# A change to a kernel

A Trainium2 kernel in Tile. Each change is traced through the code before it is run; then its result is given, and at the end why.

## The inputs

From the reference program:

~~~python
D_MODEL = 1024
BATCH = 1
SEQ = 512
DEPTH = 1
EPS = 1e-6
A_GROUPS = 8
A_GROUP_DIM = D_MODEL // A_GROUPS
A_WIDTH = A_GROUPS * A_GROUP_DIM
CHUNK = 128
B_HEADS = 8
B_HEAD_DIM = D_MODEL // 16
B_V_DIM = 2 * B_HEAD_DIM
QK_WIDTH = B_HEADS * 2 * B_HEAD_DIM
B_WIDTH = B_HEADS * B_V_DIM
Q_BLOCK = 128
IN_COLS = 2 * A_WIDTH + 2 * QK_WIDTH + B_WIDTH
N_GROUPS = 4
EXPERTS_PER_GROUP = 8
N_EXPERTS = N_GROUPS * EXPERTS_PER_GROUP
TOP_K = 2
D_EXPERT = D_MODEL // 4
MOE_BLOCK = 128
CHUNK_2 = 64
SB_BLOCK = 128
DN_HEADS = 4
DN_DK = 128
DN_DV = 128
DN_CONV = 4
SB_HEADS = 8
SB_DH = 64
DN_WIDTH = DN_HEADS * DN_DV
SB_WIDTH = SB_HEADS * SB_DH
N_BRANCH = 2
A_QKV1 = 2 * DN_HEADS * DN_DK + DN_WIDTH
A_Z1 = A_QKV1 + DN_WIDTH
A_B1 = A_Z1 + DN_HEADS
A_A1 = A_B1 + DN_HEADS
B_QKV1 = A_A1 + 3 * SB_WIDTH
B_Z1 = B_QKV1 + SB_WIDTH
G1 = B_Z1 + N_BRANCH * D_MODEL
PROJ_WIDTH = G1
_drawn_inputs = setup_inputs
def setup_inputs(seed=0):
    out = dict(first_inputs(seed))
    for name, value in second_inputs(seed + 1).items():
        if name != "x":
            out[name + "_2"] = value
    return out
def setup_inputs(seed=0):
    import zlib
    import numpy as np
    out = dict(_drawn_inputs(seed))
    spreads = {}
    factors = {'v_norm_g': 3.841,
     'b_s': 3.051,
     'q_norm_g': 4.395,
     'k_norm_g': 2.943,
     'lambda_k1': 5.281,
     'lambda_q2': 5.657,
     'sub_norm_g': 4.047,
     'b_gate': 3.865,
     'b_rg': 6.009,
     'b_re': 4.889,
     'norm_gain_2': 5.877,
     'b_gate_2': 8.0,
     'dn_out_gain_2': 8.0,
     'sb_q_gain_2': 8.0,
     'sb_k_gain_2': 8.0}
    for name, (base, spread) in spreads.items():
        noise = np.random.default_rng([zlib.crc32(name.encode()), seed]).standard_normal(out[name].shape)
        drawn = base * np.exp(spread * noise) if base else spread * noise
        out[name] = __import__('jax').numpy.asarray(drawn.astype(out[name].dtype))
    for name, factor in factors.items():
        out[name] = (out[name] * factor).astype(out[name].dtype)
    return out
~~~

## The kernel

This version passes the check below. Parts that the changes do not touch are left out, as marked.

~~~python
import math
from contextlib import ExitStack, contextmanager, nullcontext
import concourse.bass as bass
import concourse.tile as tile
from concourse import mybir
from concourse._compat import with_exitstack
from concourse.masks import make_identity
F = mybir.dt.float32
R = mybir.dt.float32r
I32 = mybir.dt.int32
BF = mybir.dt.bfloat16
AF = mybir.ActivationFunctionType
# ... lines 13 to 15 left out
P = 128
# ... lines 17 to 23 left out
    K.tc.cur_priority = value
    yield
    K.tc.cur_priority = old
def rsqrt_newton(K, out, src, scale, n, tag):
# ... lines 28 to 31 left out
    eng.tensor_scalar(v, src, scale, EPS, op0=OP.mult, op1=OP.add)
# ... lines 33 to 35 left out
    for it in range(3):
        eng.scalar_tensor_tensor(t, y, -0.5, y, op0=OP.mult, op1=OP.mult)
        eng.tensor_mul(t, t, v)
        last = eng.scalar_tensor_tensor(out if it == 2 else y, t, 1.5, y, op0=OP.add, op1=OP.mult)
    return last
def split_scaled(K, H, L, src, gain):
    K.nc.scalar.activation(H, src, AF.Copy, scale=gain)
    return K.nc.vector.scalar_tensor_tensor(L, src, gain, H.bitcast(F), op0=OP.mult, op1=OP.subtract)
def split_plain(K, H, L, src, eng=None):
    with K.tc.issue_after(K.h_after.ins) if K.h_after is not None else nullcontext():
        K.last_h = K.nc.scalar.copy(H, src)
    return (eng or K.nc.vector).tensor_sub(L, src, H.bitcast(F))
def load_w(K, W, n0, width, nk, name, hook=None):
    parts = []
    for q in range(0, nk, 4):
        raw = K.wp.tile([P, 4, width], F, name=f"raw_{name}_{q}", tag="raw", bufs=K.nraw)
        with K.tc.issue_after(K.load_after.ins) if K.load_after is not None else nullcontext():
            K.nc.sync.dma_start(raw, W[q * P:(q + 4) * P, n0:n0 + width].rearrange("(c p) n -> p c n", p=P))
        parts.append(raw)
        if q == 0 and hook is not None:
            hook()
    return parts
def dense(K, xs, W, n0, nk, evac, name, stationary="x", width=512, hook=None):
    nc = K.nc
    raws = load_w(K, W, n0, width, nk, name, hook)
    acc = [K.psd.tile([P, 512], F, name=f"acc_{name}_{t}", tag="acc") for t in range(4)]
    for k in range(0, nk, 2):
        wH = K.wp.tile([P, 2, width], R, name=f"wH_{name}_{k}", tag="wH", bufs=K.nwh)
        wL = K.wp.tile([P, 2, width], R, name=f"wL_{name}_{k}", tag="wL", bufs=K.nwh)
        split_plain(K, wH, wL, raws[k // 4][:, k % 4:k % 4 + 2], nc.gpsimd if k // 2 in K.pool_split else None)
        for kk in range(2):
            d = k + kk
            H, L = xs(d)
            for t in range(4):
                ts = slice(t * P, t * P + P)
                s, e = d == 0, d == nk - 1
                if stationary == "x":
                    nc.tensor.matmul(acc[t][:, :width], H[:, ts], wH[:, kk], start=s, stop=False)
                    nc.tensor.matmul(acc[t][:, :width], H[:, ts], wL[:, kk], start=False, stop=False)
                    nc.tensor.matmul(acc[t][:, :width], L[:, ts], wH[:, kk], start=False, stop=e)
                else:
                    nc.tensor.matmul(acc[t], wH[:, kk, ts], H, start=s, stop=False)
                    nc.tensor.matmul(acc[t], wH[:, kk, ts], L, start=False, stop=False)
                    nc.tensor.matmul(acc[t], wL[:, kk, ts], H, start=False, stop=e)
    for t in range(4):
        evac(t, acc[t])
def transpose_x(K, x, rcol, gcol, hs, name):
    nc = K.nc
    src = [K.t8.tile([P, 4, 512], F, name=f"xn_{name}{n}", tag="t8") for n in range(2)]
# ... lines 85 to 87 left out
    for d in range(8):
        ps = K.psb.tile([P, 512], F, name=f"psT_{name}_{d}", tag="b", bufs=3)
        for t in range(4):
            nc.tensor.transpose(ps[:, t * P:t * P + P], src[d // 4][:, t, (d % 4) * P:(d % 4) * P + P], K.ident)
        H, L = hs(d)
        split_scaled(K, H, L, ps, gcol[:, d:d + 1])
def row_rms(K, src, out, name, both=False, big=None):
    nc = K.nc
    ss = K.sm.tile([P, 4, 2], F, name=f"ss_{name}", tag="ss")
    for t in range(4):
        for half in range(2):
            if big is not None:
                junk = big[:, t]
            else:
                junk = K.sp.tile([P, 512], F, name=f"junk_{name}_{half}_{t}", tag=("junk", "jo")[half if both else 0],
                                 bufs=(2, 1)[half if both else 0])
            if both and half:
                nc.vector.tensor_tensor_reduce(out=junk, in0=src[half][:, t], in1=src[half][:, t], op0=OP.mult, op1=OP.add,
                                               scale=1.0, scalar=0.0, accum_out=ss[:, t, half:half + 1])
# ... lines 107 to 121 left out
        K.c_off[key] = (cols, off)
# ... lines 123 to 127 left out
    K.ident = K.cp.tile([P, P], F, name="ident")
    make_identity(K.nc, K.ident)
    K.c_off = {}
# ... lines 131 to 133 left out
    K.cc = colf
# ... lines 135 to 159 left out
    for j, nm in enumerate(("lambda_q1", "lambda_k1", "lambda_q2", "lambda_k2")):
# ... lines 161 to 166 left out
    K.alog = K.cp.tile([P, 2, 4], F, name="alog")
    for j, nm in enumerate(("a_log_2", "dt_bias_2")):
# ... lines 169 to 173 left out
def first_attention(K, I, hs, filler):
# ... lines 175 to 177 left out
    def load_half(hh):
        tok = {}
        ssq = {}
        for nm, n0 in (("q", 2048), ("k", 3072)):
            T = K.t8.tile([P, 4, 512], F, name=f"{nm}tok{hh}", tag="t8")
# ... lines 183 to 188 left out
            K.pool_split = (0, 1) if (nm, hh) == ("q", 0) else ()
# ... lines 190 to 199 left out
        V = K.t8.tile([P, 4, 512], F, name=f"vtok{hh}", tag="t8")
# ... lines 201 to 207 left out
    def scores(hh, j, Q, Kt):
        h = 4 * hh + j
        cs = slice(j * P, j * P + P)
        qk = K.t8r.tile([P, 4, 512], R, name=f"qkT{h}", tag="t8r")
        for i, (src, g) in enumerate(((Q, "gq"), (Kt, "gk"))):
            ps = K.psb.tile([P, 512], F, name=f"psqk{h}_{i}", tag="b", bufs=3)
# ... lines 214 to 222 left out
        for b in range(4):
            Ln = P * (b + 1)
            bs = slice(b * P, b * P + P)
            pss = [K.psb.tile([P, 512], F, name=f"pss{h}_{b}_{c}", tag="b", bufs=3) for c in range(2)]
# ... lines 227 to 230 left out
            for c in range(2):
                nc.vector.tensor_tensor_reduce(
                    out=s[:, c, offs[b]:offs[b] + Ln], in0=pss[c][:, :Ln], in1=bias[:, 512 - Ln:],
                    op0=OP.add, op1=OP.max, scale=1.0, scalar=-3.0e38, accum_out=mx[:, b, c:c + 1])
# ... lines 235 to 244 left out
    def mix(st, V, O):
        h, cs, s, rec, coef, offs = st
        pso = K.psb.tile([P, 4, P], F, name=f"pso{h}", tag="ob", bufs=1)
        for b in range(4):
# ... lines 249 to 251 left out
            pst = K.psb.tile([P, 4, P], F, name=f"psaT{h}_{b}", tag="b", bufs=3)
            for kb in range(b + 1):
                nc.tensor.transpose(pst[:, kb], s[:, 0, offs[b] + kb * P:offs[b] + kb * P + P], K.ident)
            aT = K.sp.tile([P, 4, P], F, name=f"aT{h}_{b}", tag="aT", bufs=2)
# ... lines 256 to 273 left out
    def yb_half(hh, O):
        H = K.t8.tile([P, 4, 512], R, name=f"ybH{hh}", tag="t8")
        L = K.t8.tile([P, 4, 512], R, name=f"ybL{hh}", tag="t8")
# ... lines 277 to 284 left out
    for hh in range(2):
        p0 = K.tc.cur_priority
        with prio(K, p0 + 10000):
            nxt = load_half(1) if hh == 0 else filler()
        if True:
            O = K.t8.tile([P, 4, 512], F, name=f"otok{hh}", tag="t8")
# ... lines 291 to 298 left out
        K.tc.cur_priority = p0 + 20000
        tok = nxt
    return halves, nxt
def gate_values(K, I, hs):
    nc = K.nc
    Vs = []
    for n in range(2):
        V = K.t8.tile([P, 4, 512], F, name=f"va{n}", tag="t8")
# ... lines 307 to 320 left out
def gating(K, I, hs, Vs):
# ... lines 322 to 334 left out
    for n in range(2):
# ... lines 336 to 344 left out
        H = K.t8.tile([P, 4, 512], R, name=f"yaH{n}", tag="t8")
        L = K.t8.tile([P, 4, 512], R, name=f"yaL{n}", tag="t8")
        def evu(t, acc):
            nc.vector.tensor_mul(z[:, t], acc, z[:, t])
            split_plain(K, H[:, t], L[:, t], z[:, t])
# ... lines 350 to 352 left out
def gate_unit(K, hs, Wg, g0, bkey, n, br, pool, tag):
    nc = K.nc
    g = pool.tile([P, 4, 512], F, name=f"g_{bkey}{br}{n}", tag=tag)
    def evg(t, acc):
        with after(K):
            nc.scalar.activation(g[:, t], acc, AF.Tanh, bias=K.cc(bkey, 8 * br + 4 * n + t), scale=0.5)
# ... lines 359 to 370 left out
def split_merged(K, ms, bkey):
    out = []
    for n in range(2):
        H = K.t8.tile([P, 4, 512], R, name=f"mH_{bkey}{n}", tag="t8")
        L = K.t8.tile([P, 4, 512], R, name=f"mL_{bkey}{n}", tag="t8")
        for t in range(0, 4, 2):
            split_plain(K, H[:, t:t + 2], L[:, t:t + 2], ms[n][:, t:t + 2])
# ... lines 378 to 381 left out
def first_block(K, I, dbg):
# ... lines 383 to 385 left out
    for half in range(2):
        t = K.t8.tile([P, 4, 512], F, name=f"x{half}", tag="t8")
# ... lines 388 to 391 left out
    K.alibi = alibi(K)
# ... lines 393 to 395 left out
    for half in range(2):
        h.append((K.t8.tile([P, 4, 512], R, name=f"hH{half}", tag="t8"),
                  K.t8.tile([P, 4, 512], R, name=f"hL{half}", tag="t8")))
# ... lines 399 to 413 left out
def out_and_logits(K, I, m, xr):
    nc = K.nc
    wr = K.cp.tile([P, 8, 36], F, name="wr")
    K.br = K.cp.tile([P, 36], F, name="br")
    with K.tc.issue_after(K.sq_last.ins) if m is not None else nullcontext():
# ... lines 419 to 424 left out
    K.g2b = gg[:, 0]
    nc.scalar.dma_start(K.g2b, I["norm2_g"].to_broadcast((P, 1024)))
    G2 = K.t8r.tile([P, 2, 1024], F, name="G2", tag="t8r")
    K.Gs = [G2[:, 0], G2[:, 1], gg[:, 1]]
    for G in K.Gs:
        nc.gpsimd.memset(G, 0.0)
    K.h2d = K.dp.tile([512, 1024], F, name="x1d")
    K.ss2 = K.sm.tile([P, 4, 2], F, name="ss_n2")
    K.pre = {}
    def prefetch(e):
        K.pre[e] = moe_weights(K, I, e)
    x1, K.lgh = [], []
    for n in range(2):
        xo = K.t8.tile([P, 4, 512], F, name=f"x1_{n}", tag="t8")
        nc.gpsimd.dma_start(xo, xr[:, :, 512 * n:512 * n + 512])
        if m is not None:
# ... lines 441 to 443 left out
        if n:
            if m is None:
# ... lines 446 to 470 left out
        for t in range(4):
            if n:
                with K.tc.issue_after(rdone.ins):
# ... lines 474 to 476 left out
        K.lgh = lgh
# ... lines 478 to 489 left out
    K.slot = K.cp.tile([P, P], F, name="slot")
    V.tensor_copy(K.slot, it[:, 0])
    K.pj = K.cp.tile([P, 9], F, name="pj")
    V.tensor_copy(K.pj, it[:, 1, 0:9])
    pf = K.pj[:, 0:1]
    K.mh = K.cp.tile([P, 2], F, name="mh")
    V.tensor_scalar(K.mh[:, 0:1], pf, 64.0, None, op0=OP.is_lt)
    V.tensor_scalar(K.mh[:, 1:2], pf, 64.0, None, op0=OP.is_ge)
    K.Cb = K.cp.tile([P, 4, 16, 11], BF, name="Cb")
# ... lines 499 to 501 left out
    K.ustr = K.cp.tile([P, 2, P], BF, name="ustr")
    V.tensor_sub(K.ustr[:, 0], K.uinc, K.ident)
    V.tensor_copy(K.ustr[:, 1], K.ones)
    K.JJ = K.cp.tile([P, 64], F, name="JJ")
    V.tensor_add(K.JJ, K.ident[:, 0:64], K.ident[:, 64:128])
def router(K):
# ... lines 508 to 511 left out
    def tmp(*shape):
# ... lines 513 to 520 left out
        elif len(shape) == 3:
# ... lines 522 to 554 left out
    pre = K.sm.tile([P, 5, 32], BF, name="precount")
    V.memset(pre[:, 0], 0.0)
    for t in range(4):
        V.tensor_add(pre[:, t + 1], pre[:, t], M[:, t])
    psp = K.psb.tile([P, 5, 32], F, name="pspos", tag="b", bufs=3)
    nc.tensor.matmul(psp[:, 0:4], K.ustr[:, 0], M[:, 0:4], start=True, stop=False)
    nc.tensor.matmul(psp[:, 0:4], K.ustr[:, 1], pre[:, 0:4], start=False, stop=True)
    nc.tensor.matmul(psp[:, 4], K.ustr[:, 1], pre[:, 4], start=True, stop=True)
    K.posm = K.cp.tile([P, 4, 32], F, name="posm")
# ... lines 564 to 566 left out
    def parts(src, out, n, eng):
        for i in range(3):
            eng.tensor_copy(out(i), src if n is None else bc(src.unsqueeze(2), (4, n)))
            if i < 2:
                eng.tensor_sub(src, src, out(i) if n is None else out(i)[:, :, 0])
    rp = tmp(4)
    nc.gpsimd.tensor_copy(rp, r2)
    parts(rp, lambda i: K.Cb[:, :, :, 2 + i], 16, nc.gpsimd)
    K.gi = K.cp.tile([P, 16], I32, name="gi")
    K.rs = K.cp.tile([P, 16], F, name="rslot")
    K.cs = K.cp.tile([P, 16], F, name="cslot")
    K.rd = K.cp.tile([P, 2, 16], F, name="rdup")
    def dispatch(k0, nk, c0, c1):
        nco = c1 - c0
        psd = K.psb.tile([P, nk, nco], F, name=f"psdisp{k0}_{c0}", tag="b", bufs=3)
        for k in range(k0, k0 + nk):
            D = one_hot(K, k)
            for t in range(4):
                nc.tensor.matmul(psd[:, k - k0], D[:, t].rearrange("p a b -> p (a b)"), K.Cb[:, t, k, c0:c1],
                                 start=(t == 0), stop=(t == 3))
        sb = K.sm.tile([P, nk, nco], F, name=f"sbd{k0}_{c0}")
        last = V.tensor_copy(sb, psd)
        ks = slice(k0, k0 + nk)
        if c0 == 0:
            last = slot_index(K, sb, K.gi[:, ks], K.rs[:, ks], nk, f"{k0}")
            dup_rows(K, K.rd[:, :, ks], K.rs[:, ks], f"{k0}")
        if c1 == 11:
            w = K.sm.tile([P, nk, 2], F, name=f"sw{k0}")
            V.tensor_reduce(w, sb[:, :, 5 - c0:11 - c0].rearrange("p k (j i) -> p k j i", i=3), axis=AX.X, op=OP.add)
            V.tensor_scalar(w[:, :, 0], w[:, :, 0], K.mh[:, 0:1], None, op0=OP.mult)
            V.scalar_tensor_tensor(K.cs[:, ks], w[:, :, 1], K.mh[:, 1:2], w[:, :, 0], op0=OP.mult, op1=OP.add)
        return last
    K.dispatch = dispatch
    done = dispatch(0, 2, 0, 5).ins
    mxc = tmp(1)
    with K.tc.issue_after(done):
        V.tensor_reduce(mxc, psp[:, 4], axis=AX.X, op=OP.max)
    K.mxi = K.cp.tile([P, 1], I32, name="mxi")
    V.tensor_copy(K.mxi, mxc)
    K.ce = K.cp.tile([P, 4, 32], F, name="ce")
    def weights():
        eg = tmp(4, 4)
        V.tensor_sub(eg, lg[:, :, 0:4], bc(gm, (4, 4)))
        nc.scalar.activation(eg, eg, AF.Exp)
        gate = tmp(4)
        V.tensor_reduce(gate, eg, axis=AX.X, op=OP.add)
        V.reciprocal(gate, gate)
        d12, e2 = tmp(4, 4), tmp(4)
        V.tensor_sub(d12, m2, m1)
        V.tensor_mul(d12, d12, og)
        V.tensor_reduce(e2, d12, axis=AX.X, op=OP.add)
        nc.scalar.activation(e2, e2, AF.Exp)
        den = tmp(4)
        V.tensor_scalar_add(den, e2, 1.0)
        V.reciprocal(den, den)
        cw = tmp(2, 4)
        V.tensor_mul(cw[:, 0], gate, den)
        V.tensor_mul(cw[:, 1], cw[:, 0], e2)
        c2 = tmp(4, 32)
        for i, (o, E) in enumerate(((K.ce, E1), (c2, E2))):
            V.tensor_mul(o, E.rearrange("p t g e -> p t (g e)"), bc(cw[:, i].unsqueeze(2), (4, 32)))
        V.tensor_add(K.ce, K.ce, c2)
        V.tensor_copy(c2, K.ce)
        parts(c2.rearrange("p t (k j) -> p t k j", j=2), lambda i: K.Cb[:, :, :, 5 + i:11:3], None, V)
    K.weights = weights
def one_hot(K, k):
    D = K.sp.tile([P, 4, 2, 64], BF, name=f"D{k}", tag="junk", bufs=2)
    K.nc.vector.tensor_tensor(D, K.posm[:, :, 2 * k:2 * k + 2].unsqueeze(3).to_broadcast((P, 4, 2, 64)),
                              K.slot[:, 0:64].unsqueeze(1).unsqueeze(1).to_broadcast((P, 4, 2, 64)), op=OP.is_equal)
    return D
def slot_index(K, sb, gi, rs, nk, nm):
    V = K.nc.vector
    f = K.sm.tile([P, nk], F, name=f"sidx{nm}")
    V.scalar_tensor_tensor(f, sb[:, :, 1], 128.0, sb[:, :, 0], op0=OP.mult, op1=OP.add)
    V.tensor_scalar(f, f, 1.0, 4096.0, op0=OP.mult, op1=OP.add)
    last = V.tensor_copy(gi, f)
    V.tensor_add(rs, sb[:, :, 2], sb[:, :, 3])
    V.tensor_add(rs, rs, sb[:, :, 4])
    return last
def dup_rows(K, rd, rs, nm):
    nc = K.nc
    ps = K.psb.tile([P, 2, rs.shape[1]], F, name=f"psrd{nm}", tag="b", bufs=3)
    for j in range(2):
        for h in range(2):
# ... lines 651 to 656 stand in the diff
        def src(w):
            return I[w][0][bass.ds(e, 1)].rearrange("o a b -> (o a) b")
        nm = "d"
    else:
        def src(w):
            return I[w][0][e]
        nm = str(e)
    w13 = []
    for q in range(2):
        t = K.t8.tile([P, 4, 512], F, name=f"w13_{nm}_{q}", tag="t8")
        for j, w in enumerate(("w1", "w3")):
            nc.sync.dma_start(t[:, :, 256 * j:256 * j + 256],
                              src(w)[512 * q:512 * q + 512, :].rearrange("(p c) n -> p c n", p=P))
        w13.append(t)
    if dyn or e == 2:
        w2 = K.wp.tile([P, 2, 1024], F, name=f"w2_{nm}", tag="raw", bufs=K.nraw)
    else:
        w2 = K.t8.tile([P, 2, 1024], F, name=f"w2_{nm}", tag="t8")
    nc.sync.dma_start(w2, src("w2").rearrange("(c p) n -> p c n", p=P))
    return w13, w2
def gather_rows(K, G, idx):
    K.nc.gpsimd.indirect_dma_start(out=G, out_offset=None, in_=K.h2d[:, :],
                                   in_offset=bass.IndirectOffsetOnAxis(ap=idx, axis=0),
                                   bounds_check=511, oob_is_err=False)
def pack_rows(K, G, nm):
    nc = K.nc
    S = K.sp.tile([P, 8, 2, 2, 64], R, name=f"S{nm}", tag="s", bufs=2)
    for q in range(2):
        ps = K.psb.tile([P, 4, 2, 64], F, name=f"psG{nm}{q}", tag="b", bufs=3)
        for d in range(4):
            nc.tensor.transpose(ps[:, d].rearrange("p a b -> p (a b)"), G[:, 512 * q + d:512 * q + 512:4], K.ident)
        H, L = S[:, 4 * q:4 * q + 4, :, 0], S[:, 4 * q:4 * q + 4, :, 1]
# ... lines 689 to 721 stand in the diff
        th = K.sp.tile([P, 2, 64], F, name=f"th{nm}{j}", tag="th", bufs=2)
        nc.scalar.activation(th, pm[:, 0:2], AF.Tanh, scale=0.5)
        hid = K.sp.tile([P, 2, 64], F, name=f"hid{nm}{j}", tag="hid", bufs=2)
        nc.vector.scalar_tensor_tensor(th, th, 1.0, pm[:, 0:2], op0=OP.add, op1=OP.mult)
        nc.vector.scalar_tensor_tensor(hid, th, 0.5, pm[:, 2:4], op0=OP.mult, op1=OP.mult)
        out.append(hid)
    return out
def expert_out(K, po, j, hid, w2):
    for n in range(2):
        for f in range(2):
            K.nc.tensor.matmul(po[n][64 * j:64 * j + 64], hid[:, f], w2[:, f, 512 * n:512 * n + 512],
                               start=(f == 0), stop=(f == 1), tile_position=(0, 64 * j))
def slot_map(K, D, nm):
    nc = K.nc
    ps = K.psb.tile([P, 512], BF, name=f"psD{nm}", tag="b", bufs=3)
    for t in range(4):
        nc.tensor.transpose(ps[:, t * P:t * P + P], D[:, t].rearrange("p a b -> p (a b)"), K.negm[:, 0])
    DT = K.sp.tile([P, 512], R, name=f"DT{nm}", tag="jo", bufs=1)
    nc.scalar.copy(DT, ps)
    return DT
def split_out(K, po, cs, nm):
    H, L = (K.sp.tile([P, 2, 512], R, name=f"Y{c}{nm}", tag="aT", bufs=2) for c in "HL")
    for n in range(2):
        split_scaled(K, H[:, n], L[:, n], po[n], cs)
    return H, L
def combine(K, H, L, DT, x, nm, out=None):
    nc = K.nc
    out = x if out is None else out
    for t in range(4):
        for n in range(2):
            acc = K.psb.tile([P, 512], F, name=f"psc{nm}{t}{n}", tag=("b", "ob")[n], bufs=(3, 1)[n])
# ... lines 753 to 762 stand in the diff
    for j in range(2):
        expert_out(K, po, j, hid[j], w[j][1])
    return po
def moe(K, I, x1):
    nc, tc = K.nc, K.tc
    pre = K.pre
    pre[2] = moe_weights(K, I, 2)
    router(K)
    for k in range(2):
        gather_rows(K, K.Gs[k], K.gi[:, k:k + 1])
    K.weights()
    overflow(K, I, K.Gs[2], x1)
    Ss, DTs = {}, {}
    def pack(k):
        Ss[k] = pack_rows(K, K.Gs[k % 3], str(k))
        if 0 < k < 13:
            gather_rows(K, K.Gs[k % 3], K.gi[:, k + 3:k + 4])
# ... lines 780 to 787 stand in the diff
                    K.dispatch(2, 4, 0, 11)
                    for g in (2, 3):
                        gather_rows(K, K.Gs[g % 3], K.gi[:, g:g + 1])
                    K.dispatch(0, 2, 5, 11)
                elif k < 3:
                    K.dispatch(1 + 5 * k, 5, 0, 11)
            else:
# ... lines 795 to 801 stand in the diff
        else:
            x2 = [K.t8.tile([P, 4, 512], F, name=f"x2_{n}", tag="t8") for n in range(2)]
            combine(K, H, L, DTs[k], x1, f"{k}", x2)
    return x2
def overflow(K, I, G, x1):
    nc, tc = K.nc, K.tc
    V = nc.vector
    pd = K.dp.tile([32, P, 4, 2], F, name="posd")
    rv = nc.values_load(K.mxi[0:1, 0:1], min_val=0, max_val=512)
    with tc.If(rv > 64):
        both = K.sp.tile([P, 32, 4, 2], F, name="posb", tag="ovf", bufs=1)
        V.tensor_copy(both[:, :, :, 0], K.posm.rearrange("p t e -> p e t"))
        V.tensor_copy(both[:, :, :, 1], K.ce.rearrange("p t e -> p e t"))
        nc.sync.dma_start(pd.rearrange("e p t i -> p e t i"), both)
        roff = K.cp.tile([P, 1], F, name="roff")
        V.memset(roff, -64.0)
        with tc.For_i(0, 4) as r:
            with tc.For_i(0, 32) as e:
                pe = K.sp.tile([P, 4, 2], F, name="pe", tag="ovp", bufs=1)
                nc.sync.dma_start(pe, pd[bass.ds(e, 1)].rearrange("o p t i -> (o p) t i"))
                V.tensor_scalar(pe[:, :, 0], pe[:, :, 0], roff, None, op0=OP.add)
                C = K.sp.tile([P, 4, 8], BF, name="ovC", tag="ovC", bufs=1)
                V.tensor_copy(C[:, :, 0:5], K.Cb[:, :, 0, 0:5])
                for i in range(3):
                    V.tensor_copy(C[:, :, 5 + i], pe[:, :, 1])
                    V.tensor_sub(pe[:, :, 1], pe[:, :, 1], C[:, :, 5 + i])
                D = K.sp.tile([P, 4, 2, 64], BF, name="ovD", tag="junk", bufs=2)
                V.tensor_tensor(D.rearrange("p t a b -> p t (a b)"), pe[:, :, 0:1].to_broadcast((P, 4, P)),
                                K.slot.unsqueeze(1).to_broadcast((P, 4, P)), op=OP.is_equal)
                ps = K.psb.tile([P, 1, 8], F, name="ovps", tag="b", bufs=3)
                for t in range(4):
                    nc.tensor.matmul(ps[:, 0], D[:, t].rearrange("p a b -> p (a b)"), C[:, t], start=(t == 0), stop=(t == 3))
                sb = K.sm.tile([P, 1, 8], F, name="ovsb")
                V.tensor_copy(sb, ps)
                gi = K.sm.tile([P, 1], I32, name="ovgi")
                rs = K.sm.tile([P, 1], F, name="ovrs")
                slot_index(K, sb, gi, rs, 1, "ov")
                rd = K.sm.tile([P, 2, 1], F, name="ovrd")
                dup_rows(K, rd, rs, "ov")
                cs = K.sm.tile([P, 1], F, name="ovcs")
                V.tensor_reduce(cs, sb[:, 0, 5:8], axis=AX.X, op=OP.add)
                gather_rows(K, G, gi)
                S = pack_rows(K, G, "ov")
                w13, w2 = moe_weights(K, I, e, dyn=True)
                hid = expert_in(K, S, [0, 1], w13, rd[:, :, 0], "ov")
                po = [K.psd.tile([P, 512], F, name=f"poov_{n}", tag="acc") for n in range(2)]
                for j in range(2):
                    expert_out(K, po, j, hid[j], w2)
                DT = slot_map(K, D, "ov")
                H, L = split_out(K, po, cs, "ov")
                combine(K, H, L, DT, x1, "ov")
            V.tensor_scalar(roff, roff, -128.0, None, op0=OP.add)
def consts2(K):
    nc = K.nc
    c = K.cp
    K.ones = c.tile([P, P], F, name="ones")
    nc.gpsimd.memset(K.ones, 1.0)
    K.uinc = c.tile([P, P], F, name="uinc")
    nc.gpsimd.affine_select(out=K.uinc, in_=K.ones, pattern=[[1, P]], base=0, channel_multiplier=-1,
                            compare_op=OP.is_ge, fill=0.0)
    up = K.sp.tile([P, P], F, name="upper", tag="junk", bufs=2)
    nc.vector.tensor_sub(up, K.uinc, K.ident)
    K.negm = c.tile([P, 2, P], BF, name="negm")
    nc.vector.tensor_copy(K.negm[:, 0], K.ident)
    nc.vector.tensor_scalar(K.negm[:, 1], up, -NEG, NEG, op0=OP.mult, op1=OP.add)
    xi = K.sp.tile([P, 2, P], I32, name="xi", tag="jo", bufs=1)
    nc.gpsimd.iota(xi[:, 0], [[1, P]], base=0, channel_multiplier=0)
    nc.gpsimd.iota(xi[:, 1], [[0, P]], base=0, channel_multiplier=1)
    nc.vector.tensor_tensor(xi[:, 0], xi[:, 0], xi[:, 1], op=OP.bitwise_xor)
    xf = K.sp.tile([P, P], F, name="xf", tag="bias", bufs=2)
    nc.vector.tensor_copy(xf, xi[:, 0])
    lm = [K.sp.tile([P, 4, P], F, name=f"lm{i}", tag="aT", bufs=2) for i in range(2)]
    lm = [lm[lb // 4][:, lb % 4] for lb in range(6)]
    for lb in range(6):
        nc.vector.scalar_tensor_tensor(lm[lb], xf, float(2 ** lb), up, op0=OP.is_ge, op1=OP.mult)
    for lb in range(5):
        nc.vector.tensor_sub(lm[lb], lm[lb], lm[lb + 1])
    K.mask0 = c.tile([P, 2, P], F, name="mask0")
    K.maskl = c.tile([P, 4, P // 2], F, name="maskl")
    nc.vector.tensor_copy(K.mask0[:, 0], lm[0])
# ... lines 882 to 892 left out
    K.ntri = c.tile([P, 2, P], R, name="ntri")
# ... lines 894 to 899 left out
def delta_inputs(K, I, hs, W):
# ... lines 901 to 903 left out
    for ti, nm in enumerate(("k", "q", "v")):
# ... lines 905 to 907 left out
        T = K.t8.tile([P, 4, 512], F, name=f"tok2{nm}", tag="t8")
        def ev(h, acc, nm=nm, U=U, T=T, col0=col0, ti=ti):
# ... lines 910 to 912 left out
            nc.scalar.activation(y, acc, AF.Copy, scale=K.cc("cw", 36 + j0))
# ... lines 914 to 916 left out
            nc.scalar.activation(th, y, AF.Tanh, scale=0.5)
# ... lines 918 to 922 left out
            if nm == "v":
                nc.scalar.activation(dst, ps, AF.Copy, scale=0.5)
# ... lines 925 to 928 left out
        K.pool_split = (0, 1) if nm == "k" else (1, 3)
        dense(K, hs, W, col0, 8, ev, f"a{nm}", stationary="w")
# ... lines 931 to 936 left out
def delta_gates(K, I, BA):
# ... lines 938 to 940 left out
    nc.scalar.activation(beta, BA[:, :, 0:4], AF.Tanh, scale=0.5)
# ... lines 942 to 946 left out
    nc.scalar.activation(l, l, AF.Exp, scale=-1.0)
# ... lines 948 to 961 left out
    be = K.sm.tile([P, 16], F, name="bexp")
    nc.vector.tensor_mul(be, beta.rearrange("p t h -> p (t h)"), ex[:, 0])
    return beta.rearrange("p t h -> p (t h)"), g, gc, ex, be
def delta_prep(K, t, tok, r, dg, qT, kqT):
    nc = K.nc
    beta, g, gc, ex, be = dg
# ... lines 968 to 990 left out
    nc.scalar.activation(DL, DL, AF.Exp, scale=-1.0)
# ... lines 992 to 1004 left out
    for h in range(4):
        nc.scalar.activation(X[:, h], pk[:, h], AF.Copy, scale=beta[:, 4 * t + h:4 * t + h + 1])
# ... lines 1007 to 1022 left out
def delta_level(K, sts, lb):
    nc = K.nc
    def out(st, nm, tag="b", bufs=3):
        ps = K.psb.tile([P, 4, P // 2], F, name=f"ps{nm}{st['t']}_{lb}", tag=tag, bufs=bufs)
# ... lines 1027 to 1048 left out
def delta_corner(K, sts, b):
    nc = K.nc
    pairs = [(slice(k, k + b), slice(k + b, k + 2 * b)) for k in range(0, P, 2 * b)]
    def out(st, nm, tag="b", bufs=3):
        return K.psb.tile([P, 4, b], F, name=f"ps{nm}{st['t']}c{b}", tag=tag, bufs=bufs)
    def mm(ps, lhsT, rhs, rows, lo, cols):
# ... lines 1055 to 1057 left out
    for st in sts:
        MT, T, Tt, X = (st["W5"][:, i] for i in range(4))
        px = out(st, "X")
        for up, lo in pairs:
            mm(px, MT, T, up, lo, up)
        for i, (up, lo) in enumerate(pairs):
            (nc.vector.tensor_copy if i else nc.scalar.copy)(X[lo, :, up], px[lo])
    if b < 64:
        for st in sts:
            MT, T, Tt, X = (st["W5"][:, i] for i in range(4))
            p2 = out(st, "T")
            for up, lo in pairs:
                mm(p2, Tt, X, lo, lo, up)
            for up, lo in pairs:
                nc.vector.tensor_sub(T[lo, :, up], T[lo, :, up], p2[lo])
    for st in sts:
        MT, T, Tt, X = (st["W5"][:, i] for i in range(4))
        p1 = out(st, "Tt", "ob", 1)
        for up, lo in pairs:
            mm(p1, X, Tt, lo, up, lo)
# ... lines 1078 to 1092 left out
def delta_scan(K, tok, dg, qT, wT, kqT, O):
    nc = K.nc
    ex = dg[3]
    S = None
    for t in range(4):
# ... lines 1098 to 1100 left out
        if t:
            pw = K.psb.tile([P, 4, P], F, name=f"psws{t}", tag="b", bufs=3)
            for h in range(4):
                nc.tensor.matmul(pw[:, h], wT[:, t, h], S[:, h], start=True, stop=True)
            nc.vector.tensor_sub(u, u, pw)
            pq = K.psb.tile([P, 4, P], F, name=f"psqs{t}", tag="b", bufs=3)
            for h in range(4):
                nc.tensor.matmul(pq[:, h], qT[:, t, h], S[:, h], start=True, stop=True)
            for h in range(4):
                nc.scalar.activation(Ot[:, h], pq[:, h], AF.Copy, scale=ex[:, 0, 4 * t + h:4 * t + h + 1])
        po = K.psb.tile([P, 4, P], F, name=f"pso2{t}", tag="b", bufs=3)
        for h in range(4):
            nc.tensor.matmul(po[:, h], kqT[:, t, h], u[:, h], start=True, stop=True)
        if t:
            nc.vector.tensor_add(Ot, Ot, po)
        else:
            nc.scalar.copy(Ot, po)
        if t < 3:
# ... lines 1119 to 1122 left out
            if t:
                for h in range(4):
                    nc.vector.scalar_tensor_tensor(Sn[:, h], S[:, h], ex[:, 1, 4 * t + h:4 * t + h + 1], pS[:, h],
# ... lines 1126 to 1128 left out
            S = Sn
def after(K):
    return K.tc.issue_after(K.act_mark.ins) if K.act_mark is not None else nullcontext()
OFFS = [0, 512, 896, 1152, 1280]
GROUPS = [(0, 1), (1, 2), (2, 4)]
def stick_qk(K, c2, Q, Kt):
    nc = K.nc
    qk = K.t8r.tile([P, 4, 512], R, name=f"qkbT{c2}", tag="t8r")
    for i, (src, gk) in enumerate(((Q, "gsq"), (Kt, "gsk"))):
        ps = K.psb.tile([P, 512], F, name=f"psqkb{c2}_{i}", tag="b", bufs=3)
# ... lines 1139 to 1142 left out
def stick_keep(K, h, qk):
# ... lines 1144 to 1146 left out
    HL = K.sp.tile([P, 2, 1280], R, name=f"spHL{h}", tag="s", bufs=2)
    LS = K.sp.tile([P, 1280], F, name=f"LS{h}", tag="kbe", bufs=2)
    for i, (k0, k1) in enumerate(GROUPS):
        o = slice(OFFS[k0], OFFS[k1])
        n = OFFS[k1] - OFFS[k0]
        pz = K.psb.tile([P, 512], F, name=f"psz{h}_{k0}", tag="b", bufs=3)
# ... lines 1153 to 1160 left out
        l = K.sp.tile([P, 512], F, name=f"l{h}_{k0}", tag=("cv", "junk")[(3 * h + i) % 2], bufs=2)[:, :n]
        sp = K.sp.tile([P, 512], F, name=f"sp{h}_{k0}", tag=("cth", "kT")[(3 * h + i) % 2], bufs=2)[:, :n]
        ab = nc.scalar.activation(l, z, AF.Abs)
        if h == 0 and k0 == 0:
            with K.tc.issue_after(ab.ins), K.tc.issue_after(K.tanh_last.ins):
                K.act_mark = nc.scalar.preload_act_table_set("natural_log_exp_and_others")
        with after(K):
            nc.scalar.activation(l, l, AF.Exp, scale=-1.0)
        K.ln_last = nc.scalar.activation(l, l, AF.Ln, bias=1.0)
        nc.vector.scalar_tensor_tensor(sp, z, 0.0, l, op0=OP.max, op1=OP.add)
        nc.vector.scalar_tensor_tensor(LS[:, o], z, 0.0, l, op0=OP.min, op1=OP.subtract)
        split_plain(K, HL[:, 0, o], HL[:, 1, o], sp)
    return HL, LS
def stick_mix(K, h, st, po, V):
# ... lines 1175 to 1177 left out
    for k0, k1 in GROUPS:
        o = slice(OFFS[k0], OFFS[k1])
        pr = K.psb.tile([P, 512], F, name=f"psr{h}_{k0}", tag="b", bufs=3)
# ... lines 1181 to 1192 left out
        for kb in range(k0, k1):
            nc.tensor.matmul(po[64 * hh:64 * hh + 64, P * kb:512], V[:, kb, h * 64:h * 64 + 64],
                             LS[:, OFFS[kb]:OFFS[kb + 1]], start=(kb == 0), stop=(kb == 3), tile_position=(0, 64 * hh))
def stick(K, Q, Kt, V, zb):
    qks = {0: stick_qk(K, 0, Q, Kt)}
    st = stick_keep(K, 0, qks[0])
    for h in range(8):
# ... lines 1200 to 1205 left out
        if h % 2 == 0:
            po = K.psb.tile([P, 512], F, name=f"psob{h}", tag="ob", bufs=1)
        stick_mix(K, h, cur, po, V)
        if h % 2:
            K.nc.vector.scalar_tensor_tensor(zb[:, h // 2], po, 0.5, zb[:, h // 2], op0=OP.mult, op1=OP.mult)
def second_block(K, I, x2, x2d):
    nc = K.nc
    W = I["w_in_2"][0]
    r3 = K.sm.tile([P, 4], F, name="r3")
    row_rms(K, x2, r3, "n3", big=K.t8.tile([P, 4, 512], F, name="sqjunk", tag="t8"))
    K.h_after = K.sq_last
# ... lines 1217 to 1219 left out
    for half in range(2):
        h.append((K.t8.tile([P, 4, 512], R, name=f"h3H{half}", tag="t8"),
                  K.t8.tile([P, 4, 512], R, name=f"h3L{half}", tag="t8")))
    hs = sel(h)
    transpose_x(K, x2, r3, K.cc("g3", 0, 8), hs, "h3")
    tok, r = delta_inputs(K, I, hs, W)
    K.pool_split, K.load_after, K.h_after = (), None, None
# ... lines 1227 to 1233 left out
    Q = K.t8.tile([P, 4, 512], F, name="qbtok", tag="t8")
# ... lines 1235 to 1240 left out
    dense(K, hs, W, 2048, 8, evA, "qbA", width=260)
    dg = delta_gates(K, I, BA)
    dense(K, hs, W, 2308, 8, evB, "qbB", width=260)
    qT = K.t8.tile([P, 4, 4, P], F, name="qT2", tag="t8")
    wT, kqT = (K.t8r.tile([P, 4, 4, P], F, name=nm, tag="t8r") for nm in ("wT2", "kqT2"))
    p0 = K.tc.cur_priority
    K.tc.cur_priority = p0 + 10000
    Kt = K.t8.tile([P, 4, 512], F, name="kbtok", tag="t8")
# ... lines 1249 to 1251 left out
    dense(K, hs, W, 2568, 8, evK, "kb")
    V = K.t8.tile([P, 4, 512], F, name="vbtok", tag="t8")
    dense(K, hs, W, 3080, 8, lambda t, acc: nc.scalar.copy(V[:, t], acc), "vb")
# ... lines 1255 to 1260 left out
    def raw_unit(n0, nm):
        Z = K.t8.tile([P, 4, 512], F, name=nm, tag="t8")
# ... lines 1263 to 1267 left out
        dense(K, hs, W, n0, 8, ev, nm, stationary="w")
        return Z
    def silu2_unit(n0, nm):
        z = K.t8.tile([P, 4, 512], F, name=nm, tag="t8")
        def evz(t, acc):
            th = K.sp.tile([P, 512], F, name=f"t{nm}{t}", tag="junk", bufs=2)
            K.tanh_last = nc.scalar.activation(th, acc, AF.Tanh, scale=0.5)
            nc.vector.scalar_tensor_tensor(z[:, t], th, 1.0, acc, op0=OP.add, op1=OP.mult)
        dense(K, hs, W, n0, 8, evz, nm, stationary="w")
# ... lines 1277 to 1305 left out
    K.tc.cur_priority = p0 + 20000
    with prio(K, p0 + 30000):
        K.pool_split = (1, 3)
        gates = {(n, br): raw_unit(4104 + 1024 * br + 512 * n, f"gr{n}{br}") for n, br in ((0, 0), (0, 1), (1, 0))}
    K.pool_split = ()
    stick(K, Q, Kt, V, zb)
    K.tc.cur_priority = p0 + 40000
    K.act_mark = K.ln_last
    for (n, br), g in gates.items():
        for t in range(4):
            with after(K):
                nc.scalar.activation(g[:, t], g[:, t], AF.Tanh, bias=K.cc("bg2", 8 * br + 4 * n + t), scale=0.5)
            nc.vector.tensor_scalar(g[:, t], g[:, t], 0.5, 0.5, op0=OP.mult, op1=OP.add)
    gates[1, 1] = gate_unit(K, hs, W, 4104, "bg2", 1, 1, K.t8, "t8")
    ys = []
    for nm, z in (("oa", za), ("ob", zb)):
        H = K.t8.tile([P, 4, 512], R, name=f"{nm}H", tag="t8")
        L = K.t8.tile([P, 4, 512], R, name=f"{nm}L", tag="t8")
        for t in range(4):
            split_plain(K, H[:, t], L[:, t], z[:, t])
# ... lines 1326 to 1334 left out
    for n in range(2):
        xo = K.t8.tile([P, 4, 512], F, name=f"xo{n}", tag="t8")
# ... lines 1337 to 1343 left out
def body(ctx: ExitStack, tc, I, O, dbg=None):
    K = Ctx()
    K.tc, K.nc = tc, tc.nc
    nc = tc.nc
    K.nraw, K.nwh = 2, 2
    K.act_mark = K.load_after = K.h_after = None
    K.pool_split = ()
    K.cp = ctx.enter_context(tc.tile_pool(name="cp", bufs=1))
    K.wp = ctx.enter_context(tc.tile_pool(name="wp", bufs=2))
    K.t8 = ctx.enter_context(tc.tile_pool(name="t8", bufs=12))
    K.t8r = ctx.enter_context(tc.tile_pool(name="t8r", bufs=2))
    K.psd = ctx.enter_context(tc.tile_pool(name="psd", bufs=4, space=PSUM))
    K.psb = ctx.enter_context(tc.tile_pool(name="psb", bufs=3, space=PSUM))
    K.dp = ctx.enter_context(tc.tile_pool(name="dp", bufs=1, space=bass.MemoryType.DRAM))
    def tok(ap):
        return ap.rearrange("(t p) d -> p t d", p=P)
    def load(name):
        xs = []
        for n in range(2):
            xo = K.t8.tile([P, 4, 512], F, name=f"ld{n}", tag="t8")
# ... lines 1364 to 1369 left out
    with ExitStack() as s1:
        K.sm = s1.enter_context(tc.tile_pool(name="sm", bufs=1))
        K.sp = s1.enter_context(tc.tile_pool(name="sp", bufs=2))
# ... lines 1373 to 1385 left out
    K.sm = ctx.enter_context(tc.tile_pool(name="sm2", bufs=1))
    K.sp = ctx.enter_context(tc.tile_pool(name="sp2", bufs=2))
# ... lines 1388 to 1409 left out
~~~

## The check

Each version is built for the chip and then run in the instruction-level simulator with its race detector on. The run must end, and the outputs must be finite and agree with the reference within bounds. A version can fail by a data race, a semaphore race, a deadlock, NaN or inf, wrong values, a read of memory that it has not written, or a refusal by the build. The simulator fills memory that was never written with NaN and refuses most reads of bytes that still belong to an earlier tile. Tile gives a tile its slot at its first write; tiles of one tag take their slots in the order in which the code first writes them, while other ready work may be reordered; a deadlock over slots is found when the kernel is built.

## Change 1, to the kernel above

~~~diff
--- before.py
+++ after.py
@@ -651,6 +651,8 @@
             nc.tensor.matmul(ps[64 * h:64 * h + 64, j], K.ident[:, 64 * j:64 * j + 64], rs, start=True, stop=True,
                              tile_position=(0, 64 * h))
     nc.vector.tensor_copy(rd, ps)
+T8K = ()
+AHEAD = 1
 def moe_weights(K, I, e, dyn=False):
     nc = K.nc
     if dyn:
@@ -689,33 +691,42 @@
         nc.scalar.copy(H, ps)
         nc.vector.tensor_sub(L, ps, H.bitcast(F))
     return S
-def expert_in(K, S, js, w13, rd, nm, mid=None):
+def split_chunk(K, w13, k, nm, lean=False):
+    nc = K.nc
+    if not lean and (k, int(nm[-2])) in T8K:
+        W = K.t8.tile([P, 4, 512], R, name=f"ewT{nm}_{k}", tag="t8")
+        wH, wL = W[:, 0:2], W[:, 2:4]
+    elif k % 4 and not lean:
+        W = K.wp.tile([P, 4, 512], R, name=f"ewHL{nm}_{k}", tag="raw", bufs=K.nraw)
+        wH, wL = W[:, 0:2], W[:, 2:4]
+    else:
+        wH = K.wp.tile([P, 2, 512], R, name=f"ewH{nm}_{k}", tag="wH", bufs=K.nwh)
+        wL = K.wp.tile([P, 2, 512], R, name=f"ewL{nm}_{k}", tag="wL", bufs=K.nwh)
+    for kk in range(2):
+        last = split_plain(K, wH[:, kk], wL[:, kk], w13[k // 4][:, k % 4 + kk],
+                           nc.gpsimd if k + kk in K.pool_split else None)
+    return wH, wL, last
+def expert_in(K, S, js, w13, rd, nm, mid=None, ready=(), ahead=None):
     nc = K.nc
     acc = [K.psd.tile([P, 512], F, name=f"acc_e{nm}{j}", tag="acc") for j in js]
     for k in range(0, 8, 2):
-        if k % 4 and len(js) == 1:
-            W = K.wp.tile([P, 4, 512], R, name=f"ewHL{nm}_{k}", tag="raw", bufs=K.nraw)
-            wH, wL = W[:, 0:2], W[:, 2:4]
-        else:
-            wH = K.wp.tile([P, 2, 512], R, name=f"ewH{nm}_{k}", tag="wH", bufs=K.nwh)
-            wL = K.wp.tile([P, 2, 512], R, name=f"ewL{nm}_{k}", tag="wL", bufs=K.nwh)
-        for kk in range(2):
-            K.last_split = spl = split_plain(K, wH[:, kk], wL[:, kk], w13[k // 4][:, k % 4 + kk],
-                                             nc.gpsimd if k + kk in K.pool_split else None)
+        wH, wL, spl = ready[k // 2] if k // 2 < len(ready) else split_chunk(K, w13, k, nm, len(js) > 1)
         for kk in range(2):
             d = k + kk
             for a, j in zip(acc, js):
                 st = S[:, d, j].rearrange("p a b -> p (a b)")
                 nc.tensor.matmul(a, st, wH[:, kk], start=(d == 0), stop=False)
                 mm = nc.tensor.matmul(a, st, wL[:, kk], start=False, stop=(d == 7))
-        K.last_in = mm
         if mid is not None and k == 2:
             with K.tc.issue_after(spl.ins), K.tc.issue_after(mm.ins):
                 mid()
+    if ahead is not None:
+        ahead()
     out = []
     for a, j in zip(acc, js):
         pre = K.sp.tile([P, 512], F, name=f"pre{nm}{j}", tag="bias", bufs=2)
-        nc.scalar.activation(pre, a, AF.Copy, scale=rd[:, j:j + 1])
+        with K.tc.issue_after(K.last_h.ins) if ahead is not None and K.ready else nullcontext():
+            nc.scalar.activation(pre, a, AF.Copy, scale=rd[:, j:j + 1])
         pm = K.psb.tile([P, 4, 64], F, name=f"pm{nm}{j}", tag="b", bufs=3)
         for f in range(4):
             nc.tensor.matmul(pm[:, f], pre[:, f * P:f * P + P], K.JJ, start=True, stop=True)
@@ -753,10 +764,15 @@
             nc.tensor.matmul(acc, DT[:, t * P:t * P + P], H[:, n], start=True, stop=False)
             nc.tensor.matmul(acc, DT[:, t * P:t * P + P], L[:, n], start=False, stop=True)
             nc.vector.tensor_add(out[n][:, t], x[n][:, t], acc)
-def experts(K, S, w, rd, nm, mids):
+def experts(K, S, w, rd, nm, mids, nxt):
     hid = []
     for j in range(2):
-        hid += expert_in(K, S, [j], w[j][0], rd, f"{nm}{j}_", mids[j])
+        ready, K.ready = K.ready, ()
+        def ahead():
+            if nxt[j] is not None:
+                w13, nn = nxt[j]()
+                K.ready = [split_chunk(K, w13, k, nn) for k in range(0, 2 * AHEAD, 2)]
+        hid += expert_in(K, S, [j], w[j][0], rd, f"{nm}{j}_", mids[j], ready, ahead)
         if j == 0 and K.after_in is not None:
             K.after_in()
     po = [K.psd.tile([P, 512], F, name=f"po{nm}_{n}", tag="acc") for n in range(2)]
@@ -780,8 +796,16 @@
     pack(0)
     K.pool_split = (1, 3, 5, 7)
     K.after_in = None
+    K.ready = ()
+    def fetch(e):
+        if e not in pre:
+            pre[e] = moe_weights(K, I, e)
+        return pre[e]
     for k in range(16):
-        w = [pre[e] if e in pre else moe_weights(K, I, e) for e in (2 * k, 2 * k + 1)]
+        w = [fetch(e) for e in (2 * k, 2 * k + 1)]
+        nxt = [lambda e=2 * k + 1 + j: (fetch(e)[0], f"{e // 2}{e % 2}_") for j in range(2)]
+        if k == 15:
+            nxt[1] = None
         def mid(j):
             if j == 0:
                 if k == 0:
@@ -795,7 +819,7 @@
                 if k < 15:
                     pack(k + 1)
                 DTs[k] = slot_map(K, one_hot(K, k), f"{k}")
-        po = experts(K, Ss[k], w, K.rd[:, :, k], f"{k}", [lambda: mid(0), lambda: mid(1)])
+        po = experts(K, Ss[k], w, K.rd[:, :, k], f"{k}", [lambda: mid(0), lambda: mid(1)], nxt)
         H, L = split_out(K, po, K.cs[:, k:k + 1], f"{k}")
         if k < 15:
             K.after_in = lambda H=H, L=L, k=k: combine(K, H, L, DTs[k], x1, f"{k}")
~~~

### Trace

1. Hunks in the diff's order.
 - Constants `T8K = ()` and `AHEAD = 1` are added.
 - `split_chunk` takes over the weight-split code. Its tags are `t8` (only if `T8K` matches), `raw` and `wH`/`wL`.
 - `expert_in` gains `ready` and `ahead`, takes chunk `k//2` from `ready` if present, and drops the writes of `K.last_in` and `K.last_split`. It calls `ahead()` before the evacuation and puts the `pre` activation behind `K.last_h`.
 - `experts` gains `nxt`, swaps `K.ready` out, and builds the next expert's first chunk.
 - `moe` gains `K.ready = ()`, `fetch`, and `nxt` with `nxt[1] = None` at k=15, and passes `nxt` on.
 No new PSUM tile, no new shape in SBUF.

2. Tag choice in `split_chunk`. Before: `if k % 4 and len(js) == 1` took `raw`. Now `lean` is `len(js) > 1`, so `elif k % 4 and not lean` selects the same: k=2,6 to `raw` and k=0,4 to `wH`/`wL`. Overflow calls with js=[0,1], so lean is True and all four chunks use `wH`/`wL`, as before. The first branch evaluates `int(nm[-2])`; for "ov" that would be int("o"), an exception. `not lean and` cuts it off. For "00_" or "151_", `nm[-2]` is a digit, and membership in `()` is False. Shapes are [P,4,512] R or [P,2,512] R, the sizes those tags held before.

3. Does the prefetched chunk belong to the right expert? In trip k, `nxt[j]` has e = 2k+1+j.
 - k=0, j=0: e=1, name "01_", consumed by `expert_in` of j=1, whose weights are `w[1][0]` from `fetch(1)`, the same tiles.
 - k=0, j=1: e=2, name "10_", consumed at k=1, j=0, where `w[0]` is `fetch(2)`, found in `pre`.
 - k=7, j=1: e=16, name "80_", used at k=8.
 - k=15, j=0: e=31; j=1: `nxt[1]` is None and nothing is built.
 The lambda binds `e` as a default. `ahead` reads `j` and `nxt` from its scope, but it is called inside the same trip. `nxt[1] = None` follows the list's creation. Values therefore match.

4. `ready` flow. `ready, K.ready = K.ready, ()` evaluates the right side first, so the old list reaches `expert_in`. At k=0, j=0 it is `()`, length 0, and chunk 0 is split in place. Afterwards `range(0, 2, 2)` gives one chunk, `ready[0]`, for k=0; k=2 has 1 < 1 False and splits normally. `spl` at k==2 comes from the fresh chunk, so `issue_after(spl.ins)` is well defined. `overflow` runs before `K.ready = ()` is set; does its `expert_in` read a missing `K.ready`? `ahead is not None and K.ready` stops at the first term. Names are bound.

5. Slots of `wH` and `wL`, two each. First-write order before: e0k0, e0k4, e1k0, e1k4. The order in code now is e0k0, e0k4, then e1k0 from `ahead()`, then e1k4. It is the same sequence. e1k0 reuses e0k0's slot after e0's matmuls d=0,1, which precede the `ahead` call and wait on nothing later. e1k4 takes e0k4's slot once d=4,5 are done. Tile tracks the release by all accessors, so an early write over live weights is held back.

6. Slots of `raw`. Expert 2's `w2` holds one until `expert_out` at k=1; ewHL chunks use the rest. The prefetch makes only chunk 0, so no `raw` request moves across another. Even with one free slot, e0k2 then e0k6 go through it, each freed by its own matmuls.

7. Slots of `t8`, twelve. Does the earlier `fetch(2k+2)` jam? It takes two w13 tiles and one w2.
 - Start: x1 2, experts 0 and 1 six, expert 2's w13 two: 10.
 - k=1 top: expert 3 takes three, beside the 10 once expert 0's w13 is free.
 - k=1, j=1 `ahead`: expert 4. Live: x1 2, expert 2 w13 at most 2, expert 3 three, new 3: 10. Experts 0 and 1 ended with `expert_out` of k=0, earlier.
 - k=7, j=1: x1 2, expert 14 three at most, expert 15 three, expert 16 three: 11. Expert 14's w13 is free after j=0's splits, leaving 9.
 - k=8 top: expert 17 with expert 15 and 16 and x1: 11, plus expert 14's w2 gives 12 at most, and that w2 is released by k=7's `expert_out`, which is earlier in code.
 - k=15: x1 2, experts 30 and 31 six, x2 two: 10.
 The tag of `gg` is in left-out lines.

8. The added edge: `pre` behind `K.last_h`. Both sit on ScalarE (`K.nc.scalar.copy` and `activation`). Could it close a cycle? `last_h` needs the next w13 (a DMA) and the `wH` slot. The DMA needs `t8` slots. At k=1, j=1 these come from expert 0's and 1's tiles, whose last users are `expert_out` of k=0. At k=7, j=1 they come from experts 12 and 13 and expert 14's w13. None waits on this trip's `pre`. The slot needs the current expert's d=0,1 matmuls, which need S and chunk 0, both before. The path from `pre` runs forward only: pm, th, hid, po. No cycle.

9. PSUM. `acc` for j, `acc` for j+1 and two `po` use the four `psd` slots in the old order. While `pre` waits for the edge, `acc` is held longer, but `last_h` requires no `acc`. Tag `b` tiles come from `mid`, `pm` and `combine` in unchanged order. Different engines on one bank stay serialized by Tile's dependencies.

10. VectorE/GpSimd neighbours. The prefetch puts an H copy on ScalarE and an L subtract on VectorE for k+kk=0, on GpSimd for 1. The Trainium skill (GPSIMD Engine Reference) says that consecutive Pool instructions do not synchronise the Q7 cores, so the L write next to `gather_rows` deserves a look: the gather writes G and reads `K.gi`, the subtract touches w13, wH and wL, disjoint bytes, and `tensor_sub` keeps each partition to itself. All operands are SBUF, so no PSUM operand reaches GpSimd. `mid` and gathers do not read wL.

11. Removed names. `K.last_in` and `K.last_split` are read nowhere in the printed text; `K.last_h` is written by `split_plain` before use. Some lines are left out, so whether one of them reads either name is not shown. Nothing more can be rested on that.

12. Weighing. Values, slot order and edges close on printed lines. The riskiest new access is the H copy of expert 2k+2 in trip k with `pre` ordered behind it; it closes because its slots are released by `expert_out` of the previous trip and by the already issued matmuls. The residual doubt is a hidden reader of a dropped attribute, which would stop the build. The forecast is that the version passes.

Verdict before the run: it passes the check (chance of passing: 86 in 100).

### Result

The version passed the check.

## Why change 1 passed

A near version deadlocked:

~~~text
DeadlockException: Deadlock detected!
Tile w2_d_4556 (needed by I-4464, BassTileConditionalBlock from kernel.py::810) is waiting for a slot of tag 'raw' of pool 'wp' (bufs=2); only 1 of that tag's slots is held (by w2_2_4343), but this control-flow block can't start until as many are free as its body uses.
If the tiles on a line above must be live at the same time, raise bufs= for their tag or give some of them another tag.
  line 1405, in kernel: with tile.TileContext(nc) as tc:
~~~

From that version to this one (the hunks that bear on the fault; 6 others are left out):

~~~diff
--- before.py
+++ after.py
@@ -690,16 +692,24 @@
         nc.vector.tensor_sub(L, ps, H.bitcast(F))
     return S
-def expert_in(K, S, js, w13, rd, nm, mid=None):
+def split_chunk(K, w13, k, nm, lean=False):
+    nc = K.nc
+    if not lean and (k, int(nm[-2])) in T8K:
+        W = K.t8.tile([P, 4, 512], R, name=f"ewT{nm}_{k}", tag="t8")
+        wH, wL = W[:, 0:2], W[:, 2:4]
+    elif k % 4 and not lean:
+        W = K.wp.tile([P, 4, 512], R, name=f"ewHL{nm}_{k}", tag="raw", bufs=K.nraw)
+        wH, wL = W[:, 0:2], W[:, 2:4]
+    else:
+        wH = K.wp.tile([P, 2, 512], R, name=f"ewH{nm}_{k}", tag="wH", bufs=K.nwh)
+        wL = K.wp.tile([P, 2, 512], R, name=f"ewL{nm}_{k}", tag="wL", bufs=K.nwh)
+    for kk in range(2):
+        last = split_plain(K, wH[:, kk], wL[:, kk], w13[k // 4][:, k % 4 + kk],
+                           nc.gpsimd if k + kk in K.pool_split else None)
+    return wH, wL, last
+def expert_in(K, S, js, w13, rd, nm, mid=None, ready=(), ahead=None):
     nc = K.nc
     acc = [K.psd.tile([P, 512], F, name=f"acc_e{nm}{j}", tag="acc") for j in js]
     for k in range(0, 8, 2):
-        if k % 4:
-            wH = K.wp.tile([P, 4, 512], R, name=f"ewH{nm}_{k}", tag="raw", bufs=K.nraw)[:, 0:2]
-        else:
-            wH = K.wp.tile([P, 2, 512], R, name=f"ewH{nm}_{k}", tag="wH", bufs=K.nwh)
-        wL = w13[k // 4][:, k % 4:k % 4 + 2]
-        for kk in range(2):
-            K.last_split = spl = split_plain(K, wH[:, kk], wL[:, kk], wL[:, kk].bitcast(F),
-                                             nc.gpsimd if k + kk in K.pool_split else None)
+        wH, wL, spl = ready[k // 2] if k // 2 < len(ready) else split_chunk(K, w13, k, nm, len(js) > 1)
         for kk in range(2):
             d = k + kk
~~~

The fragile place is the `overflow` block. Before it, `pre[2] = moe_weights(K, I, 2)` puts `w2_2` into one of the two `raw` slots. `expert_out` at k=1, after the block, is its last reader. Inside the block, `moe_weights(K, I, e, dyn=True)` takes a `raw` slot for `w2_d` and holds it until the block's own `expert_out`.

The near version's `expert_in` chose `raw` by `if k % 4:` alone, so with js=[0, 1] chunks 2 and 6 also took `raw` while `w2_d` was live. The body then needed 2 slots with only 1 free. The message names exactly this: `w2_d_4556` waits, `w2_2_4343` holds one slot, and the block "can't start until as many are free as its body uses".

In this version the call passes `len(js) > 1` as `lean`, and `elif k % 4 and not lean:` sends all overflow chunks to `wH`/`wL`. The body then needs one `raw` slot, which is free. The kernel before the change had the same protection in `if k % 4 and len(js) == 1:`.

The deciding rule comes from the message: a control-flow block can't start until as many slots of a tag are free as its body uses for the tiles that it first writes. The build found the deadlock, so no program reached a chip. Prefetching an expert's chunk 0 asks for no `raw` slot, and its `wH`/`wL` requests keep their code order.

The trace in hindsight. The forecast was right. Step 2 decided it: it showed that `lean` keeps overflow's four chunks on `wH`/`wL`. Step 6 counted `w2_2` in `raw` until k=1, but only against the main loop. Neither step counted the slots that the `If` body needs at its start, so the closest risk was closed without being named. Step 7's holder `gg` and step 11's possible reader of a dropped attribute rested on left-out lines; the pass settles both doubts for the build.

To carry over. When a change moves the tag choice of a helper shared by the main loop and a control-flow block, count the slots of each tag that the block's body uses, and add the tiles already held across the block's start that the body does not use, such as `w2_2`.
